# The opening warm-up matmuls on TensorE, extended with reduced-precision products of several widths

A Trainium2 kernel in raw Bass, reviewed for correctness before it was run.

## The reference

~~~python
import math, functools
import jax, jax.numpy as jnp
from jax import lax
import numpy as np
D_MODEL = 1024
BATCH = 1
SEQ = 512
DEPTH = 1
DEC_BATCH = 8
DEC_SEQ = 1
PAST_LEN = 2048
PAGE_SIZE = 128
DA_HEADS = D_MODEL // 256
DA_QK = 64
DA_V = 2 * DA_QK
DA_QCOLS = DA_HEADS * 2 * DA_QK
DA_COLS = 2 * DA_QCOLS + DA_HEADS * DA_V
DA_SCALE = DA_QK ** -0.5
RW_DIM = D_MODEL // 2
RW_HEAD = 64
RW_HEADS = RW_DIM // RW_HEAD
RW_W_LORA = 64
RW_A_LORA = 64
RW_G_LORA = 128
RW_PROJ = 3 * RW_DIM + RW_W_LORA + RW_A_LORA + RW_G_LORA
RW_GN_EPS = 64e-5
IN_COLS = DA_COLS + RW_PROJ
MIX_WIDTH = DA_HEADS * DA_V + RW_DIM
D_FF = ((8 * D_MODEL // 3 + 127) // 128) * 128
ROPE_THETA = 10000.0
QBLOCK = 128
ALPHA = (2 * DEPTH) ** 0.25
BETA = (8 * DEPTH) ** -0.25
LN_EPS = 1e-5
NEG = -1e30
kernel_name = 'hymba_diffattn_rwkv7_macaron_deepnorm_step'
def _layernorm(x, g, b):
    xf = x.astype(jnp.float32)
    mu = jnp.mean(xf, -1, keepdims=True)
    var = jnp.mean(jnp.square(xf - mu), -1, keepdims=True)
    return ((xf - mu) * lax.rsqrt(var + LN_EPS) * g + b).astype(x.dtype)
def _swiglu(x, w_gu, w_down):
    gate, up = jnp.split(x @ w_gu, 2, axis=-1)
    return (jax.nn.silu(gate) * up) @ w_down
def _rope(x, pos):
    half = DA_QK // 2
    inv = ROPE_THETA ** (-jnp.arange(half, dtype=jnp.float32) / half)
    ang = pos.astype(jnp.float32)[:, None] * inv[None, :]
    cos = jnp.cos(ang)[None, :, None, None, :]
    sin = jnp.sin(ang)[None, :, None, None, :]
    xf = x.astype(jnp.float32)
    x1, x2 = xf[..., :half], xf[..., half:]
    return jnp.concatenate([x1 * cos - x2 * sin, x2 * cos + x1 * sin], -1).astype(x.dtype)
def _diff_weights(logits, lam):
    p = jax.nn.softmax(logits, axis=-1)
    return p[:, :, 0] - lam * p[:, :, 1]
def _attn_prompt(q, k, v, lam):
    B, S = q.shape[0], q.shape[1]
    nb = S // QBLOCK
    qb = jnp.swapaxes(q.reshape(B, nb, QBLOCK, DA_HEADS, 2, DA_QK), 0, 1)
    kpos = jnp.arange(S)
    def one(args):
        q_blk, i = args
        qpos = i * QBLOCK + jnp.arange(QBLOCK)
        logits = jnp.einsum('bqhmd,bkhmd->bhmqk', q_blk, k,
                            preferred_element_type=jnp.float32) * DA_SCALE
        logits = jnp.where(kpos[None, :] <= qpos[:, None], logits, NEG)
        attn = _diff_weights(logits, lam).astype(v.dtype)
        return jnp.einsum('bhqk,bkhe->bqhe', attn, v)
    out = lax.map(one, (qb, jnp.arange(nb)))
    return jnp.swapaxes(out, 0, 1).reshape(B, S, DA_HEADS, DA_V)
def _attn_sample(q, k, v, lam, k_past, v_past):
    T = q.shape[1]
    P = k_past.shape[1]
    lp = jnp.einsum('bqhmd,bkhmd->bhmqk', q, k_past, preferred_element_type=jnp.float32)
    ln = jnp.einsum('bqhmd,bkhmd->bhmqk', q, k, preferred_element_type=jnp.float32)
    ln = jnp.where(jnp.tril(jnp.ones((T, T), dtype=bool)), ln, NEG)
    logits = jnp.concatenate([lp, ln], axis=-1) * DA_SCALE
    attn = _diff_weights(logits, lam).astype(v.dtype)
    return (jnp.einsum('bhqk,bkhe->bqhe', attn[..., :P], v_past)
            + jnp.einsum('bhqk,bkhe->bqhe', attn[..., P:], v))
def _rwkv7(prw, shift, wkv, p):
    B, T, _ = prw.shape
    dt = prw.dtype
    prev = jnp.concatenate([shift.astype(dt), prw[:, :-1]], axis=1)
    xm = (prw + (prev - prw) * p['rw_mu']).astype(jnp.float32)
    o1, o2, o3 = RW_DIM, 2 * RW_DIM, 3 * RW_DIM
    o4 = o3 + RW_W_LORA
    o5 = o4 + RW_A_LORA
    r, k, v = xm[..., :o1], xm[..., o1:o2], xm[..., o2:o3]
    xw, xa, xg = xm[..., o3:o4], xm[..., o4:o5], xm[..., o5:]
    w_log = -jax.nn.softplus(-(p['rw_w0'] + jnp.tanh(xw) @ p['rw_w2'])) - 0.5
    decay = jnp.exp(-jnp.exp(w_log))
    a = jax.nn.sigmoid(p['rw_a0'] + xa @ p['rw_a2'])
    g = jax.nn.sigmoid(xg) @ p['rw_g2']
    hs = (B, T, RW_HEADS, RW_HEAD)
    kk = (k * p['rw_k_k']).reshape(hs)
    kk = kk / jnp.maximum(jnp.sqrt(jnp.sum(kk * kk, -1, keepdims=True)), 1e-12)
    k = k * (1.0 + (a - 1.0) * p['rw_k_a'])
    r, k, v, decay, a = [t.reshape(hs) for t in (r, k, v, decay, a)]
    b = kk * a
    xs = tuple(jnp.swapaxes(t, 0, 1) for t in (r, decay, k, v, kk, b))
    def step(S, inp):
        r_t, w_t, k_t, v_t, kk_t, b_t = inp
        sa = jnp.einsum('bhvk,bhk->bhv', S, -kk_t)
        S = (S * w_t[:, :, None, :] + sa[..., None] * b_t[:, :, None, :]
             + v_t[..., None] * k_t[:, :, None, :])
        return S, jnp.einsum('bhvk,bhk->bhv', S, r_t)
    S_fin, o = lax.scan(step, wkv.astype(jnp.float32), xs)
    o = jnp.swapaxes(o, 0, 1)
    mu = jnp.mean(o, -1, keepdims=True)
    var = jnp.mean(jnp.square(o - mu), -1, keepdims=True)
    o = ((o - mu) * lax.rsqrt(var + RW_GN_EPS) * p['rw_lnx_g'].reshape(RW_HEADS, RW_HEAD)
         + p['rw_lnx_b'].reshape(RW_HEADS, RW_HEAD))
    o = o + jnp.sum(r * k * p['rw_r_k'], -1, keepdims=True) * v
    o = o.reshape(B, T, RW_DIM) * g
    return o.astype(dt), S_fin.astype(wkv.dtype), prw[:, -1:]
def _layer(x, p, lam_init, positions, attn_fn, shift, wkv):
    B, T, _ = x.shape
    h = _layernorm(ALPHA * x + 0.5 * _swiglu(x, p['ffa_w_gu'], p['ffa_w_down']),
                   p['ln1_g'], p['ln1_b'])
    proj = h @ p['w_in']
    q = _rope(proj[..., :DA_QCOLS].reshape(B, T, DA_HEADS, 2, DA_QK), positions)
    k = _rope(proj[..., DA_QCOLS:2 * DA_QCOLS].reshape(B, T, DA_HEADS, 2, DA_QK), positions)
    v = proj[..., 2 * DA_QCOLS:DA_COLS].reshape(B, T, DA_HEADS, DA_V)
    prw = proj[..., DA_COLS:]
    lq1, lk1 = p['da_lq1'].astype(jnp.float32), p['da_lk1'].astype(jnp.float32)
    lq2, lk2 = p['da_lq2'].astype(jnp.float32), p['da_lk2'].astype(jnp.float32)
    lam = jnp.exp(jnp.sum(lq1 * lk1)) - jnp.exp(jnp.sum(lq2 * lk2)) + lam_init
    o_da = attn_fn(q, k, v, lam).astype(jnp.float32)
    o_da = (o_da * lax.rsqrt(jnp.mean(o_da * o_da, -1, keepdims=True) + LN_EPS)
            * p['da_subln_g'] * (1.0 - lam_init))
    o_rw, wkv_new, shift_new = _rwkv7(prw, shift, wkv, p)
    mix = jnp.concatenate([o_da.reshape(B, T, DA_HEADS * DA_V).astype(x.dtype), o_rw],
                          axis=-1) @ p['w_out']
    h = _layernorm(ALPHA * h + mix, p['ln2_g'], p['ln2_b'])
    y = _layernorm(ALPHA * h + 0.5 * _swiglu(h, p['ffb_w_gu'], p['ffb_w_down']),
                   p['ln3_g'], p['ln3_b'])
    return y, k.reshape(B, T, DA_HEADS, 2 * DA_QK), v, wkv_new, shift_new
def setup_inputs(seed: int = 0) -> dict:
    key = jax.random.key(seed)
    ks = iter(jax.random.split(key, 64))
    def nrm(shape, scale):
        return jax.random.normal(next(ks), shape, jnp.float32) * scale
    n_pages = PAST_LEN // PAGE_SIZE
    n_used = DEC_BATCH * n_pages
    n_pool = n_used + max(1, n_used // 4)
    page_table = jax.random.permutation(next(ks), n_pool)[:n_used].reshape(
        DEC_BATCH, n_pages).astype(jnp.int32)
    col_scale = jnp.concatenate([
        jnp.ones((2 * DA_QCOLS,), jnp.float32),
        jnp.full((DA_HEADS * DA_V,), BETA, jnp.float32),
        jnp.ones((2 * RW_DIM,), jnp.float32),
        jnp.full((RW_DIM,), BETA, jnp.float32),
        jnp.ones((RW_W_LORA + RW_A_LORA + RW_G_LORA,), jnp.float32)])
    L = DEPTH
    return {
        'x_prompt': nrm((BATCH, SEQ, D_MODEL), 1.0),
        'x_sample': nrm((DEC_BATCH, DEC_SEQ, D_MODEL), 1.0),
        'cache_k': nrm((L, n_pool, PAGE_SIZE, DA_HEADS, 2 * DA_QK), 1.0),
        'cache_v': nrm((L, n_pool, PAGE_SIZE, DA_HEADS, DA_V), BETA),
        'state_wkv': nrm((L, DEC_BATCH, RW_HEADS, RW_HEAD, RW_HEAD), 0.5),
        'state_shift': nrm((L, DEC_BATCH, 1, RW_PROJ), 1.0),
        'page_table': page_table,
        'ffa_w_gu': nrm((L, D_MODEL, 2 * D_FF), D_MODEL ** -0.5),
        'ffa_w_down': nrm((L, D_FF, D_MODEL), BETA * D_FF ** -0.5),
        'ffb_w_gu': nrm((L, D_MODEL, 2 * D_FF), D_MODEL ** -0.5),
        'ffb_w_down': nrm((L, D_FF, D_MODEL), BETA * D_FF ** -0.5),
        'ln1_g': 1.0 + nrm((L, D_MODEL), 0.05),
        'ln1_b': nrm((L, D_MODEL), 0.01),
        'ln2_g': 1.0 + nrm((L, D_MODEL), 0.05),
        'ln2_b': nrm((L, D_MODEL), 0.01),
        'ln3_g': 1.0 + nrm((L, D_MODEL), 0.05),
        'ln3_b': nrm((L, D_MODEL), 0.01),
        'w_in': nrm((L, D_MODEL, IN_COLS), D_MODEL ** -0.5) * col_scale,
        'w_out': nrm((L, MIX_WIDTH, D_MODEL), BETA * MIX_WIDTH ** -0.5),
        'da_lq1': nrm((L, DA_QK), 0.1),
        'da_lk1': nrm((L, DA_QK), 0.1),
        'da_lq2': nrm((L, DA_QK), 0.1),
        'da_lk2': nrm((L, DA_QK), 0.1),
        'da_subln_g': 1.0 + nrm((L, DA_V), 0.05),
        'rw_mu': jax.random.uniform(next(ks), (L, RW_PROJ), jnp.float32),
        'rw_w0': jax.random.uniform(next(ks), (L, RW_DIM), jnp.float32, -5.0, 0.5),
        'rw_w2': nrm((L, RW_W_LORA, RW_DIM), 0.5 * RW_W_LORA ** -0.5),
        'rw_a0': nrm((L, RW_DIM), 0.1),
        'rw_a2': nrm((L, RW_A_LORA, RW_DIM), RW_A_LORA ** -0.5),
        'rw_g2': nrm((L, RW_G_LORA, RW_DIM), RW_G_LORA ** -0.5),
        'rw_k_k': 0.85 + nrm((L, RW_DIM), 0.05),
        'rw_k_a': 1.0 + nrm((L, RW_DIM), 0.05),
        'rw_r_k': nrm((L, RW_HEADS, RW_HEAD), 0.1),
        'rw_lnx_g': 1.0 + nrm((L, RW_DIM), 0.05),
        'rw_lnx_b': nrm((L, RW_DIM), 0.01),
    }
def reference(x_prompt, x_sample, cache_k, cache_v, state_wkv, state_shift, page_table,
              ffa_w_gu, ffa_w_down, ffb_w_gu, ffb_w_down,
              ln1_g, ln1_b, ln2_g, ln2_b, ln3_g, ln3_b,
              w_in, w_out, da_lq1, da_lk1, da_lq2, da_lk2, da_subln_g,
              rw_mu, rw_w0, rw_w2, rw_a0, rw_a2, rw_g2, rw_k_k, rw_k_a, rw_r_k,
              rw_lnx_g, rw_lnx_b):
    B, S, _ = x_prompt.shape
    DB, T, _ = x_sample.shape
    n_pages = page_table.shape[1]
    past = n_pages * PAGE_SIZE
    pos_prompt = jnp.arange(S)
    pos_sample = past + jnp.arange(T)
    y_prompt, y_sample = x_prompt, x_sample
    kp_l, vp_l, wp_l, sp_l, ks_l, vs_l, ws_l, ss_l = [], [], [], [], [], [], [], []
    for l in range(DEPTH):
        p = dict(ffa_w_gu=ffa_w_gu[l], ffa_w_down=ffa_w_down[l],
                 ffb_w_gu=ffb_w_gu[l], ffb_w_down=ffb_w_down[l],
                 ln1_g=ln1_g[l], ln1_b=ln1_b[l], ln2_g=ln2_g[l], ln2_b=ln2_b[l],
                 ln3_g=ln3_g[l], ln3_b=ln3_b[l], w_in=w_in[l], w_out=w_out[l],
                 da_lq1=da_lq1[l], da_lk1=da_lk1[l], da_lq2=da_lq2[l], da_lk2=da_lk2[l],
                 da_subln_g=da_subln_g[l], rw_mu=rw_mu[l], rw_w0=rw_w0[l],
                 rw_w2=rw_w2[l], rw_a0=rw_a0[l], rw_a2=rw_a2[l], rw_g2=rw_g2[l],
                 rw_k_k=rw_k_k[l], rw_k_a=rw_k_a[l], rw_r_k=rw_r_k[l],
                 rw_lnx_g=rw_lnx_g[l], rw_lnx_b=rw_lnx_b[l])
        lam_init = 0.8 - 0.6 * math.exp(-0.3 * l)
        shift0 = jnp.zeros((B, 1, RW_PROJ), x_prompt.dtype)
        wkv0 = jnp.zeros((B, RW_HEADS, RW_HEAD, RW_HEAD), x_prompt.dtype)
        y_prompt, kp, vp, wp, sp = _layer(y_prompt, p, lam_init, pos_prompt,
                                          _attn_prompt, shift0, wkv0)
        k_past = cache_k[l][page_table].reshape(DB, past, DA_HEADS, 2, DA_QK)
        v_past = cache_v[l][page_table].reshape(DB, past, DA_HEADS, DA_V)
        attn_fn = functools.partial(_attn_sample, k_past=k_past, v_past=v_past)
        y_sample, ks, vs, ws, ss = _layer(y_sample, p, lam_init, pos_sample, attn_fn,
                                          state_shift[l], state_wkv[l])
        kp_l.append(kp); vp_l.append(vp); wp_l.append(wp); sp_l.append(sp)
        ks_l.append(ks); vs_l.append(vs); ws_l.append(ws); ss_l.append(ss)
    k_prompt = jnp.stack(kp_l)
    v_prompt = jnp.stack(vp_l)
    wkv_prompt = jnp.stack(wp_l)
    shift_prompt = jnp.stack(sp_l)
    k_sample = jnp.stack(ks_l)
    v_sample = jnp.stack(vs_l)
    wkv_sample = jnp.stack(ws_l)
    shift_sample = jnp.stack(ss_l)
    return (y_prompt, y_sample, k_prompt, v_prompt, wkv_prompt, shift_prompt,
            k_sample, v_sample, wkv_sample, shift_sample)
_drawn_inputs = setup_inputs
def setup_inputs(seed=0):
    import zlib
    import numpy as np
    out = dict(_drawn_inputs(seed))
    spreads = {}
    factors = {'ln2_b': 5.68,
     'ln3_b': 5.719,
     'da_lq1': 8.0,
     'da_lk1': 8.0,
     'da_lq2': 6.845,
     'da_lk2': 8.0,
     'da_subln_g': 3.812,
     'rw_lnx_g': 6.495,
     'rw_lnx_b': 56.115}
    for name, (base, spread) in spreads.items():
        noise = np.random.default_rng([zlib.crc32(name.encode()), seed]).standard_normal(out[name].shape)
        drawn = base * np.exp(spread * noise) if base else spread * noise
        out[name] = __import__('jax').numpy.asarray(drawn.astype(out[name].dtype))
    for name, factor in factors.items():
        out[name] = (out[name] * factor).astype(out[name].dtype)
    return out
~~~

## The kernel before

This version passed the check below.

Parts that the change does not touch are left out, as marked.

~~~python
import math
import numpy as np
import concourse.bass as bass
from concourse import mybir
from contextlib import ExitStack
P = 128
D_MODEL, SEQ, DEC = 1024, 512, 8
TOK = SEQ + DEC
HALF = TOK // 2
DC = D_MODEL // P
D_FF = 2816
FC = D_FF // P
DA_HEADS, DA_QK = 4, 64
RW_DIM, RW_PROJ = 512, 1792
RC = RW_PROJ // P
IN_CHUNKS = 3 * DA_HEADS + RC
PAST, PAGE = 2048, 128
PAGES = PAST // PAGE
POOL = 160
ALPHA = 2 ** 0.25
LN_EPS = 1e-5
GN_EPS = 64e-5
LAM_INIT = 0.8 - 0.6 * math.exp(-0.0)
SCALE = DA_QK ** -0.5
NEG = -2.0 ** 99
CH = 64
NCH = SEQ // CH
LEVELS = (1, 2, 4, 8, 16, 32)
GROUPS = (7, 7, 8)
GROUP_AT = (0, 7, 14)
PLAIN = (4, 4)
C_ID, C_SWAP, C_HEAD, C_CENTER = (P * n for n in range(4))
C_STRICT, C_INCL, C_LOW1, C_UNIT = (P * 4 + CH * n for n in range(4))
C_LEV = C_UNIT + CH
C_KEEP = C_LEV + CH * (len(LEVELS) - 1)
NCONST = C_KEEP + CH
L_CAUSAL, L_ROWS, L_PICK, L_SIGN = 0, P, P + 64, P + 96
NLATE = L_SIGN + 2
V_LN = 0
V_SUB = V_LN + 6 * DC
V_MU = V_SUB + 1
V_PAIR = V_MU + RC
V_PICK = V_PAIR + 28
NVEC = V_PICK + 4
GROUP, RING_GROUPS = 4, 2
QUARTERS = PAGES // GROUP
# ... lines 47 to 74 left out
class Sevens:
    ORDER = (1, 6, 7, 5, 2, 4, 3)
# ... lines 77 to 92 left out
PAIR_BODY = [(0, DC, (0, 1), True, True), (0, DC, (2, 3), True, True)]
IN_BODY = [(0, DC, (0, 1), True, True), (0, DC, (0, 1), True, True)]
DOWN_BODY = [[(0, n, (0, 1), True, True), (0, n, (2, 3), True, True)] for n in GROUPS]
# ... lines 96 to 98 left out
def layer(nc, x_in, gu_a, down_a, w_in, w_out, gu_b, down_b, consts, vecs, lams, lora, g2,
          cache_k, cache_v, pages, state_in, shift_in,
          y_out, k_out, v_out, wkv_out, shift_out, wkv_s_out):
    f32, f32r, i32 = mybir.dt.float32, mybir.dt.float32r, mybir.dt.int32
    ALU, ACT, AX = mybir.AluOpType, mybir.ActivationFunctionType, mybir.AxisListType
    LATE_RING = (2, 3, 0, 1)
# ... lines 105 to 120 left out
    STAGES = (up_a, *(x for two in zip(sevens_a, downs_a) for x in two), inp_head, inp, inp_tail, outp, up_b,
              *(x for two in zip(sevens_b, downs_b) for x in two))
    hi_dram = nc.dram_tensor("trunk_hi", (P, DC, TOK), f32, kind="Internal").ap()
    lo_dram = nc.dram_tensor("trunk_lo", (P, DC, TOK), f32, kind="Internal").ap()
    gates_dram = nc.dram_tensor("early_gates", (4, P, TOK), f32, kind="Internal").ap()
    ctx = ExitStack()
    with ctx:
        def sb(name, shape, dt=f32, to=ctx):
            return to.enter_context(nc.sbuf_tensor(name, shape, dt))
        def sem(name):
            return ctx.enter_context(nc.semaphore(name))
        BANKS = ctx.enter_context(nc.psum_tensor("banks", [P, 8, 512], f32))
        acc = [BANKS[:, 2 * n:2 * n + 2, :] for n in range(4)]
        trunk = ExitStack()
        XH = sb("x_hi", [P, DC, TOK], f32r, trunk)
        XL = sb("x_lo", [P, DC, TOK], f32r, trunk)
        RAW = [sb(f"weights_raw{n}", [P, DC, 2 * P], f32, trunk) for n in range(2)]
        OPEN_HI, OPEN_LO = (sb(n, [P, 8, 4 * P], f32r, trunk) for n in ("weights_hi", "weights_lo"))
        WH, WL = ([x[:, 2 * n:2 * n + 2, :].rearrange("p a (k n) -> p (a k) n", n=P) for n in range(4)] for x in (OPEN_HI, OPEN_LO))
        SUMS = [sb("summed_weights0", [P, 4, 4 * P], f32, trunk)]
        trunk.close()
        mixing = ExitStack()
        PP = [sb(f"inverse{u}", [P, 2, 256], f32, mixing)[:, :, :] for u in range(2)]
        DG = [sb(f"state_added{u}", [P, SEQ], f32, mixing)[:, :] for u in range(2)]
        ST = [sb(f"decode_state{u}", [P, SEQ], f32, mixing) for u in range(2)]
        PD, VB = (sb(n, [P, SEQ], f32, mixing)[:, :] for n in ("state_products", "value_blocks"))
        VT = sb("values_turned", [P, SEQ], f32, mixing)[:, :]
        OT = [sb(f"group_out{u}", [P, TOK], f32, mixing)[:, :] for u in range(2)]
        LATE = sb("late_constants", [P, NLATE], f32, mixing)
        MASKS = LATE[:, L_CAUSAL:L_CAUSAL + P].bitcast(mybir.dt.bfloat16)
        CW, WO, SM8 = (sb(n, [P, w], f32, mixing) for n, w in (("weight_columns", 64), ("own_weights", 64), ("own_values", 32)))
        AT = sb("weights_turned", [P, 4, SEQ], f32, mixing)
        PR = [[sb(f"map{m}{u}", [P, SEQ], f32, mixing)[:, :] for m in range(2)] for u in range(2)]
        TT, MT, RKT, PT, YY, TKK, TV = (
            [sb(f"{n}{u}", [P, 2, 256], f32, mixing)[:, :, :] for u in range(2)]
            for n in ("t_turned", "m_turned", "rk_turned", "inverse_turned", "level_y", "tokens_k", "tokens_v"))
        UA, BR = ([sb(f"{n}{u}", [P, 2, SEQ], f32, mixing) for u in range(2)] for n in ("uv_tokens_a", "tokens_b_rb_turned"))
        UV, TA, TB, RBT = ([x[u][:, n, :].rearrange("p (h m) -> p h m", h=2) for u in range(2)] for x in (UA, BR) for n in range(2))
        mixing.close()
        region = sb("first_region", [P, 4 * max((22 + 7 + 4 + 2 + 2 + 2) * SEQ + 2 * TOK + NLATE + 160, 2 * DC * TOK + 12 * DC * P + 16 * P)], mybir.dt.uint8)
        Y = sb("y_sum", [P, DC, TOK])
        SCR = sb("scratch", [P, 6, TOK])
        VEC = sb("feature_vectors", [P, NVEC])
        MEAN = sb("mean_weights", [P, P])
        EPS = sb("epsilons", [P, 6])
        COS, SIN = Y[:, 0, :], Y[:, 1, :]
        ffn = ExitStack()
        HH = sb("hidden_hi", [P, max(GROUPS), TOK], f32r, ffn)
        HL = sb("hidden_lo", [P, max(GROUPS), TOK], f32r, ffn)
        XSH = sb("x_sums_hi", [P, 4, 4, HALF], f32r, ffn)
        whole_sums = ExitStack()
        XS = sb("x_sums", [P, 4, 4, HALF], f32, whole_sums)
        whole_sums.close()
        XSL = sb("x_sums_lo", [P, 4, 4, HALF], f32r, ffn)
        MORE_HI, MORE_LO = (sb(n, [P, 7, 4 * P], f32r, ffn) for n in ("more_weights_hi", "more_weights_lo"))
# ... lines 176 to 180 left out
        MIXED = sb("mixed_parts", [P, IN_CHUNKS, TOK], f32r, mixed)
        sb("mixed_gap", [P, NCONST + RING_GROUPS * GROUP * 512 + 4 * P], f32, mixed)
        MIXED_EARLY = sb("mixed_early", [P, 4, TOK], f32r, mixed)
        mixed.close()
        PROJ = sb("projected", [P, IN_CHUNKS, TOK])
        CONST = sb("constants", [P, NCONST])
        PG = [sb(f"cache_pages{n}", [P, GROUP, 512]) for n in range(RING_GROUPS)]
        LORA = sb("lora_weights", [P, 4, P])
        LG2 = LORA
        FEATURES = sb("features", [P, 4 * TOK])
        FB, FK = ([FEATURES[:, SEQ * (2 * n + u):SEQ * (2 * n + u + 1)] for u in range(2)] for n in range(2))
        RARAR = sb("receptances_and_keys", [P, 6, SEQ])
        FA, FR = ([RARAR[:, n, :] for n in at] for at in ((2, 3), (0, 1, 4, 5)))
        FAR = [RARAR[:, i:i + 3:2, :] for i in range(4)]
# ... lines 195 to 199 left out
        MH = Chunks([MIXED[:, c, :] for c in range(8, 12)] + [MIXED_EARLY[:, 0, :], MIXED_EARLY[:, 1, :], MIXED[:, 0, :], MIXED[:, 1, :]])
        ML = Chunks([MIXED[:, c, :] for c in (2, 3, 6, 7)] + [MIXED_EARLY[:, 2, :], MIXED_EARLY[:, 3, :], MIXED[:, 4, :], MIXED[:, 5, :]])
        FACTOR = Y[:, 7, :]
        LAM = sb("lambda", [P, 8])
        SHIFT, SHROWS = sb("shift_rows", [P, RC, DEC]), sb("last_rows", [P, RC, DEC + 1])
        KEPT, KEPT_KA = sb("kept_share", [P, RC]), sb("kept_key", [P, 4])
        TABLE = sb("page_ids", [1, DEC * PAGES], i32)
        SM = sb("decode_small", [P, 16])
        QZ = sb("query_columns", [P, DA_HEADS, DEC, 32])
        WZ = QZ[:, :, :, :].rearrange("p h b c -> p (h b c)").rearrange("p (n c) -> p n c", c=64)
        SMP = sb("prompt_small", [P, 16])
        GAIN = sb("gains", [P, 4, NCH])
        STEP = sb("step_columns", [P, 4, 3, DEC])
        LAMV = FA[0]
        GS = (SCR[:, 2, :], SCR[:, 3, :])
        GROUP_STAT = SCR[:, 5, 0:HALF]
        ZERO = SCR[:, 4, 0:P]
# ... lines 217 to 225 left out
        X_PARTS = ((0, 1), (1, 2), (2, 4), (4, 6), (6, 8))
# ... lines 227 to 235 left out
        def accv(s):
            return acc[s][:, :, 0:HALF]
        def raw_room(sp, block):
            if block < 2:
# ... lines 240 to 252 left out
        HALVES = [RAW[0][:, 4 * n:4 * n + 4, :].rearrange("p k (a n) -> p (k a) n", n=P) for n in range(2)]
# ... lines 254 to 282 left out
        def multiply_slab(pe, pr, i, k, hi, lo, ready=None, order=None, inside=None, part=None):
# ... lines 284 to 289 left out
            for t in tiles:
# ... lines 291 to 296 left out
                for n, (w, x) in enumerate(((WH, hi), (WH, lo), (WL, hi))):
                    for a in range(2):
                        mm = nc.tensor.matmul(acc[s][:, a, 0:HALF], w[slot][:, t, :],
                                              x[:, k0 + t, HALF * a:HALF * a + HALF],
                                              start=begins and t == tiles[0] and n == 0,
                                              stop=ends and t == tiles[-1] and n == 2)
            mm.then_inc(slab_used, 1)
        def multiply_woven(pe, slabs, seq, hi, lo, ready, begun=None):
            order, seen = begun or ([], {})
            for n, (k, t) in enumerate(seq):
# ... lines 307 to 317 left out
                for m, (w, x) in enumerate(((WH, hi), (WH, lo), (WL, hi))):
                    for a in range(2):
                        mm = nc.tensor.matmul(acc[s][:, a, 0:HALF], w[slot][:, t, :], x[:, t, HALF * a:HALF * a + HALF],
                                              start=seen[k] == 1 and m == 0, stop=seen[k] == nk and m == 2)
                if seen[k] == nk:
# ... lines 323 to 329 left out
        SUM_AT = {"first": 3, "last": 5}
        PART_N = {"outer": 1, "first": 2, "last": 3}
        COMBINE = {"second": 1, "third": 2, "ends": 3, "gates": 4, "hidden": 5}
        X_STEP = ({("sum", 0): 1, ("sum", 1): 2, ("sum", 2): 3, ("sum", 3): 4, ("low", 1): 5, ("low", 2): 6, ("low", 0): 7, ("low", 3): 8},
                  {(what, n): 4 * (what == "low") + n + 1 for what in ("sum", "low") for n in range(4)})
        X_PASS = ({1: 1, 2: 2, 0: 3, 3: 4}, {0: 1, 1: 2, 2: 3, 3: 4})
        WEIGHT_AT = {4: 0, 1: 1, 2: 2, 5: 3, 6: 4, 7: 5, 3: 6}
        BANK_OF = {1: 0, 6: 1, 7: 2, 5: 3, 4: 4, 2: 5, 3: 6}
        X_SUM = {5: 0, 6: 1, 7: 2, 4: 3}
        X_PIECES = ((0, 0), (1, 0), (2, 0), (0, 1), (1, 1), (2, 1), (3, None), (4, None), (5, None), (6, None), (7, None))
        HI, LO = (OPEN_HI, MORE_HI), (OPEN_LO, MORE_LO)
# ... lines 341 to 344 left out
        def product_bank(which):
            n = BANK_OF[which]
            return acc[n // 2][:, n % 2, 0:HALF]
        def sums_of(sv, j):
            return SUMS[j % 2]
# ... lines 350 to 357 left out
        SPANS = SCR[:, :, :].rearrange("p a (b n) -> p (a b) n", n=HALF)
# ... lines 359 to 363 left out
        SECOND, THIRD, FIRST, END, LAST_UP = range(5)
# ... lines 365 to 414 left out
        def outer_sums_vector(dve, sv, j):
            dve.wait_ge(raw_ready[sv.raw_slot(j)], sv.raw_count(j))
            raw, to = raw_quarters(sv, j), sums_of(sv, j)
            two = to[:, :, :].rearrange("p (a b) n -> p a b n", b=2)[:, :, 0, :]
            nc.vector.tensor_tensor(two, raw[:, 0:2, :], raw[:, 3:4, :].broadcast_to([P, 2, 4 * P]), ALU.add).then_inc(g("summed"), 1)
            dve.wait_ge(g("summed"), 3 * sv.pair(j) + 1)
            nc.vector.tensor_tensor(to[:, 1, :], to[:, 0, :], raw[:, 1, :], ALU.add).then_inc(g("summed"), 1)
# ... lines 422 to 457 left out
        PART_OF = {1: "outer", 2: "outer", 4: "outer", 5: "first", 6: "first", 7: "last", 3: "last"}
        DRAINED_BY = {6: "second", 7: "third", 5: "ends", 2: "gates", 4: "gates", 3: "gates"}
# ... lines 460 to 485 left out
        def ends_vector(dve, sv, j):
            dve.wait_ge(g("product"), sv.done(j, 5))
            dve.wait_ge(g("combined"), combined_at(sv, j, "third"))
            nc.vector.tensor_tensor(scratch(j, END, 2), acc[1][:, 1:2, 0:HALF].broadcast_to([P, 2, HALF]), scratch(j, SECOND, 2),
                                    ALU.add).then_inc(g("combined"), 1)
        def gates_vector(dve, sv, j):
# ... lines 492 to 705 left out
        NORMED = (downs_a[-1], outp, downs_b[-1])
        def set_of(n, s):
            return (s + 2) % 4 if n == 1 else s
        QUART = TOK // 4
# ... lines 710 to 719 left out
        EIGHTH = TOK // 8
        def folded(m, h):
            return SCR[:, 1 + m // 4, QUART * (m % 4) + EIGHTH * h:QUART * (m % 4) + EIGHTH * h + EIGHTH]
        FOLD = 384
        def folded_half_tensor(out, x, h, start, stop):
            for q in range(4):
                t = HALF * h + EIGHTH * q
                mm = nc.tensor.matmul(out[32 * q:32 * q + 32, :], MEAN[:, 0:32], x[:, t:t + EIGHTH], start=start, stop=stop)
            return mm
        def variance_bank(n, h):
            return acc[set_of(n, 0)][:, h, 0:EIGHTH]
        def shift_bank(n, h):
            return acc[set_of(n, 1)][:, h, FOLD:FOLD + EIGHTH]
        def spread_half_tensor(out, m, h):
            for q in range(4):
                pick = VEC[:, V_PICK + q:V_PICK + q + 1].broadcast_to([P, P])
                mm = nc.tensor.matmul(out[:, h, EIGHTH * q:EIGHTH * q + EIGHTH], pick, folded(m, h), start=True, stop=True)
            return mm
        def first_mean_tensor(pe, n):
            for c in (0, 2):
                was_summed(pe, n, c)
            for a in range(2):
                mm = nc.tensor.matmul(acc[set_of(n, 2)][:, a, 0:HALF], MEAN[:, :], Y[:, 0, HALF * a:HALF * a + HALF], start=True, stop=True)
            mm.then_inc(g("first_mean"), 1)
        def first_mean_scalar(act, n):
# ... lines 745 to 773 left out
        def last_centre_vector(dve, n, h):
# ... lines 775 to 777 left out
            if h:
                dve.wait_ge(slab_used, NORMED[n].slab(1, last_slab(n, DC - 1)) + 1)
                nc.vector.tensor_tensor(out, acc[s][:, h, 0:HALF], out, ALU.add).then_inc(acc_free[s], 1)
            else:
                dve.wait_ge(g("last_half"), n + 1)
                nc.vector.tensor_tensor(out, acc[s][:, h, 0:HALF], out, ALU.add).then_inc(g("last_half_centred"), 1)
        def square_scalar(act, n, c):
            centred(act, n, c)
# ... lines 786 to 815 left out
        def shift_spread_tensor(pe, n, h):
            pe.wait_ge(g("shift_copied"), 2 * n + h + 1)
            spread_half_tensor(acc[set_of(n, 1)], 4, h).then_inc(g("shift_spread"), 1)
        def inverse_spread_tensor(pe, n, h):
            pe.wait_ge(rstd_done, 2 * n + h + 1)
            spread_half_tensor(acc[set_of(n, 2)], 3, h).then_inc(g("inverse_spread"), 1)
        def last_slab_tensor(pe, pr, n, hi, lo):
            k = pr.slabs - 1
# ... lines 824 to 828 left out
            for a in range(2):
                for t in range(nk):
                    for m, (w, x) in enumerate(((WH, hi), (WH, lo), (WL, hi))):
                        mm = nc.tensor.matmul(acc[s][:, a, 0:HALF], w[slot][:, t, :], x[:, k0 + t, HALF * a:HALF * a + HALF],
                                              start=begins and t == 0 and m == 0, stop=t == nk - 1 and m == 2)
                    if t == nk - 1:
# ... lines 835 to 910 left out
        POOL_SHIFTS = (2, 4, 6)
        PARTS = X_PIECES
        LAST_PARTS = ((0, 0), (1, 0), (0, 1), (1, 1), (2, None), (3, None), (4, None), (5, None), (6, None), (7, None))
        LAST_TAKEN = ((0, 0), (1, 0), (0, 1), (1, 1), (3, None), (5, None), (7, None))
        def piece(t, c, h):
            return t[:, c, :] if h is None else t[:, c, HALF * h:HALF * h + HALF]
        def in_banks(s, h):
            return accv(s) if h is None else acc[s][:, h, 0:HALF]
        def by_bank(x, h):
            return halves(x) if h is None else x
# ... lines 921 to 927 left out
        def shift_out_scalar(act, n, h):
            act.wait_ge(g("shift_spread"), 2 * n + h + 1)
            nc.scalar.activation(piece(SCR, 0, h), acc[set_of(n, 1)][:, h, 0:HALF], ACT.Copy).then_inc(g("shift_out"), 1)
        def inverse_out_scalar(act, n, h):
            act.wait_ge(g("inverse_spread"), 2 * n + h + 1)
            nc.scalar.activation(piece(SCR, 5, h), acc[set_of(n, 2)][:, h, 0:HALF], ACT.Copy).then_inc(g("inverse_out"), 1)
        def biased_scalar(act, n, e):
            c, h = (LAST_PARTS if n == 2 else PARTS)[e]
# ... lines 936 to 1045 left out
        def multiply_halved(pe, pr, n):
# ... lines 1047 to 1049 left out
            def matmul(k, c, h, m):
                w, x = ((WH, XH), (WL, XH), (WH, XL))[m]
                s = pr.body[k // 2][2][k % 2]
                return nc.tensor.matmul(acc[s][:, h, 0:HALF], w[pr.slot(0, k)][:, c, :], x[:, c, HALF * h:HALF * h + HALF],
                                        start=c == 0 and m == 0, stop=c == DC - 1 and m == 2)
            def high(k, c, h):
# ... lines 1056 to 1115 left out
        def bank(n):
            return acc[n // 2][:, n % 2, :]
        def pv(i, n):
            c = V_PAIR + 7 * i + n
# ... lines 1120 to 1123 left out
        ORDER = ((0, 1), (2, 3), (24, 25), (4, 5), (6, 7), (16, 17), (12, 13), (20, 21), (8, 9), (10, 11),
                 (18, 19), (14, 15), (22, 23))
        CHUNK = [c for two in ORDER for c in two]
        N_IN = len(CHUNK)
        SHIFTED = [c for c in CHUNK if c >= 12]
# ... lines 1129 to 1143 left out
        OPENED_AT = {1: (("tokB", 2), ("tokK", 2)), 2: (("tokV", 2), ("tokA", 2)), 3: (("tokB", 3), ("tokK", 3)),
                     4: (("tokV", 3), ("tokA", 3)), 5: (("T+R", 2),), 6: (("T+R", 3),), 7: (("M+R", 2),),
                     "before": (("T", 2), ("T", 3)), "behind": (("M+R", 3),)}
        UV_LEVELS = (3, 4)
# ... lines 1148 to 1226 left out
        N_LEVELS = len(LEVELS) - 1
        JOBS = ring_order()
        JOB_AT = {name: n for n, (name, _, _) in enumerate(JOBS)}
        READER = {name: reader for name, reader, _ in JOBS}
        READS, FIRST_BANK, BEFORE = {}, {}, {}
# ... lines 1232 to 1262 left out
        def two_banks(name):
            return acc[FIRST_BANK[name] // 2]
        def wide(name):
            return two_banks(name)[:, :, 0:HALF]
# ... lines 1267 to 1272 left out
        def masked(c):
            return const(c, CH).unsqueeze(1).unsqueeze(1).broadcast_to([P, 2, 4, CH])
        def level_mask(l):
            return masked(C_LEV + CH * l)
        LW, AG, KN, CUM, DD, E1 = (SCR[:, n, :] for n in range(6))
        OWN_BANK, DECODE_BANK, TURN_BANK = 6, 7, 6
        KAPPA = math.exp(-0.5)
# ... lines 1280 to 1290 left out
        def unfolded_tensor(out, u, x):
            for n, h in ((0, 0), (1, 1), (0, 1), (1, 0)):
                at = 64 * n + 32 * u
                pick = CONST[at:at + 32, C_ID + at + 16 * h:C_ID + at + 16 * h + 1].broadcast_to([32, 64])
                mm = nc.tensor.matmul(out[64 * h:64 * h + 64, n, 0:HALF], pick, x[at:at + 32, 0:HALF], start=True, stop=True)
            return mm
        def half_lora_tensor(i, h):
            for part in range(2):
                rows = slice(64 * part, 64 * part + 64)
                mm = nc.tensor.matmul(acc[2][:, part, 0:HALF], LORA[rows, i, :], PROJ[rows, 24, HALF * h:HALF * h + HALF],
                                      start=True, stop=True)
            mm.then_inc(g("lora_done"), 1)
        HALF_AT = {12: (0, 0), 13: (0, 1), 14: (2, 0), 16: (2, 1), 17: (3, 0), 18: (1, 0), 19: (1, 1), 20: (3, 1)}
        HALF_ORDER = list(HALF_AT.values())
        EARLY_ROWS = (0, 1, 4, 5)
        KEYS_INVERSE = Y[:, 1, 0:HALF]
        def half_done(eng, half):
            eng.wait_ge(g("lora_done"), HALF_ORDER.index(half) + 1)
        def half_free(pe, j):
            if j == 12:
# ... lines 1311 to 1315 left out
            else:
                pe.wait_ge(g("lora_read"), HALF_ORDER.index(HALF_AT[j]))
        def half_read(eng, half):
            eng.wait_ge(g("lora_read"), HALF_ORDER.index(half) + 1)
        def lora_gates_scalar(act, half):
            i, h = half
            half_done(act, half)
            if i == 1:
                act.wait_ge(g("step_columns"), 1)
            if i >= 2:
                act.wait_ge(g("roped"), 8)
            for part in range(2):
                to = Y[:, EARLY_ROWS[2 * i - 4 + part], :] if i >= 2 else (LW, AG)[part]
                ins = nc.scalar.activation(to[:, HALF * h:HALF * h + HALF], acc[2][:, part, 0:HALF], ACT.Sigmoid, bias=pv(i, part))
            ins.then_inc(g("lora_read"), 1)
        def early_gate_out(act, n):
# ... lines 1332 to 1337 left out
        def early_keys_tensor(pe):
            pe.wait_ge(g("keys_normed"), 2)
            pe.wait_ge(g("early_squares"), 2)
            folded_tensor(acc[2][:, 0, :], (Y[:, 4, :], Y[:, 5, :])).then_inc(g("early_summed"), 1)
        def early_keys_scalar(act):
            act.wait_ge(g("early_summed"), 1)
            nc.scalar.activation(KEYS_INVERSE, acc[2][:, 0, 0:HALF], ACT.Sqrt).then_inc(g("early_normed"), 1)
        def early_keys_vector(dve):
            dve.wait_ge(g("early_normed"), 1)
# ... lines 1347 to 1371 left out
        def exponents_vector(dve, i):
# ... lines 1373 to 1379 left out
            dd = DD[:, 0:SEQ].rearrange("p (c n) -> p c n", n=CH)
            then(nc.vector.tensor_tensor(dd, cum, cum[:, :, CH // 2 - 1:CH // 2].broadcast_to([P, NCH, CH]), ALU.subtract))
            nc.vector.tensor_tensor(GAIN[:, i, 0:NCH - 1].unsqueeze(2), dd[:, 0:NCH - 1, CH - 1:CH],
                                    cum[:, 1:NCH, CH // 2 - 1:CH // 2], ALU.add)
            then(nc.vector.tensor_copy(GAIN[:, i, NCH - 1:NCH].unsqueeze(2), dd[:, NCH - 1:NCH, CH - 1:CH]))
            nc.vector.tensor_tensor(CUM[:, 0:SEQ], DD[:, 0:SEQ], LW[:, 0:SEQ], ALU.subtract).then_inc(g("exponents"), 1)
        def scan_vector(dve, i, half):
            dve.wait_ge(g("gates"), i + 1)
            for c in range(4 * half, 4 * half + 4):
                at = slice(CH * c, CH * c + CH)
                ins = nc.vector.tensor_tensor_scan(CUM[:, at], const(C_KEEP, CH), LW[:, at], 0.0, ALU.mult, ALU.add)
            ins.then_inc(g("scanned"), 1)
        def exponents_pool(pool, i):
# ... lines 1393 to 1395 left out
            dd = DD[:, 0:SEQ].rearrange("p (c n) -> p c n", n=CH)
            then(pool.tensor_tensor(dd, cum, cum[:, :, CH // 2 - 1:CH // 2].broadcast_to([P, NCH, CH]), ALU.subtract))
            pool.tensor_tensor(GAIN[:, i, 0:NCH - 1].unsqueeze(2), dd[:, 0:NCH - 1, CH - 1:CH],
                               cum[:, 1:NCH, CH // 2 - 1:CH // 2], ALU.add)
# ... lines 1400 to 1462 left out
        def drain_scalar(act, j):
# ... lines 1464 to 1469 left out
            else:
                act.wait_ge(g("vectors_set"), 1)
                nc.scalar.activation(halves(pj(c)), accv(s), ACT.Copy, scale=KEPT[:, c - 12:c - 11])
                nc.scalar.activation(SHROWS[:, c - 12, :], acc[s][:, 1, HALF - DEC - 1:HALF], ACT.Copy).then_inc(g("dblock"), 1)
        def shift_vector(dve, j):
            s, c = slab_set(j), CHUNK[j]
            mu, out, raw = VEC[:, V_MU + c - 12:V_MU + c - 11], pj(c), acc[s]
            dve.wait_ge(g("dblock"), SHIFTED.index(c) + 1)
            for o, b, w in ((1, 0, HALF - 1), (HALF + 1, 1, SEQ - HALF - 1)):
# ... lines 1479 to 1483 left out
        def vectors_vector(dve):
# ... lines 1485 to 1489 left out
            then(nc.vector.tensor_tensor(SHIFT[:, :, :], SHIFT[:, :, :],
                                         VEC[:, V_MU:V_MU + RC].unsqueeze(2).broadcast_to([P, RC, DEC]), ALU.mult))
            dve.wait_ge(g("lams_in"), 16)
            nc.vector.tensor_tensor(LAMV[:, 0:64], LAMV[:, 0:64], LAMV[:, 64:128], ALU.mult)
# ... lines 1494 to 1499 left out
        def input_tensor(pe):
            pe_groups = 0
            for j in range(N_IN):
# ... lines 1503 to 1512 left out
                if j in (15, 21):
                    pe.wait_ge(g("keys_squared"), j // 21 + 1)
                    half_read(pe, HALF_AT[j - 1])
                    summed_tensor(acc[2], const(C_HEAD), KN).then_inc(g("keys_summed"), 1)
                if j >= 10:
                    if j == 10:
# ... lines 1519 to 1588 left out
        N_GROUPS = QUARTERS * DEC
        LOGITS = Y[:, :, :].rearrange("p (x c) n -> p x c n", x=2)[:, :, 2:4, 0:SEQ]
        def logits(q):
            return LOGITS[:, q // 2, q % 2, :]
        VALUE_GROUPS = 5
        LATE_SLOT = 4
# ... lines 1595 to 1684 left out
        def decode_weights_tensor(pe, r):
# ... lines 1686 to 1695 left out
            pe.wait_ge(g("weights_out"), 2)
            nc.tensor.matmul(bank(DECODE_BANK)[:, 0:64], MEAN[:, :], WO[:, :], start=True, stop=True).then_inc(g("own_spread"), 1)
            pe.wait_ge(g("own_out"), 1)
            pe.wait_ge(g("zeros_set"), 1)
# ... lines 1700 to 1715 left out
        OV = VT
# ... lines 1717 to 1740 left out
        QT_TILES = SEQ // P
        LAST_TICK = 11
# ... lines 1743 to 1823 left out
        def attention_max_vector(dve, t, a, b):
            if logits_at(t, a, b):
                i, qt = logits_at(t, a, b)
                dve.wait_ge(g("logits"), 4 * i + qt + 1)
                nc.vector.reduce_max(small(qt, 0, 2), acc[2][:, :, 0:P * (qt + 1)], AX.X, negate=True).then_inc(g("max_neg"), 1)
        def attention_sums_vector(dve, t, a, b):
            if logits_at(t, a, b):
# ... lines 1831 to 1922 left out
        LEVEL_GROUPS = ((0, 0, 0, 0, 0, 0, 0, 0, 0, 0), (0, 1, 1, 1, 1, 1, 1, 1, 0, 0))
# ... lines 1924 to 2075 left out
        def chain_tensor(pe, two, nxt):
            a, b = two
            for n in range(1, NCH):
# ... lines 2079 to 2090 left out
                if nxt and n in (4, 5):
                    pe.wait_ge(g("d_max"), 1)
                    nc.tensor.matmul(bank(DECODE_BANK), MEAN[:, :], MEAN[:, 0:1].broadcast_to([P, 512]), start=True, stop=True)
                if n == 4:
                    step_tensor(pe, b, 2)
# ... lines 2096 to 2285 left out
        def per_key(x):
            return x.unsqueeze(2).broadcast_to([P, DEC, CH])
        UNIT = const(C_UNIT, CH).unsqueeze(1).broadcast_to([P, DEC, CH])
        def step_begin_pool(pool, i):
# ... lines 2290 to 2439 left out
        def solve_vector(dve, two, nxt):
# ... lines 2441 to 2456 left out
            for i in two:
                name = ("D", i)
                take(dve, name)
                gain = GAIN[:, i, :].rearrange("p (j q) -> p q j", q=2).unsqueeze(3).broadcast_to([P, 2, 4, CH])
                was_read(nc.vector.tensor_tensor(by_parity(DG[i % 2][:, :]), heads(two_banks(name)[:, :, 0:256]), gain, ALU.mult), name)
        def chain_vector(dve, two, nxt):
# ... lines 2463 to 2532 left out
        RMS = SCR[:, 4, 0:SEQ]
        RMS_SQUARES = [SCR[:, n, 0:SEQ] for n in (2, 3, 4, 5)]
        RMS_BANK = 4
        SPREAD_BANKS = (5, TURN_BANK, RMS_BANK, 5)
# ... lines 2537 to 2542 left out
        def rms_tensor(pe):
            for i in range(DA_HEADS):
                pe.wait_ge(g("m_squared"), i + 1)
                for q in range(4):
                    mm = nc.tensor.matmul(bank(RMS_BANK)[32 * q:32 * q + 32, P * i:P * i + P], MEAN[:, 0:32],
                                          RMS_SQUARES[i][:, P * q:P * q + P], start=True, stop=True)
            mm.then_inc(g("m_summed"), 1)
# ... lines 2550 to 2556 left out
        def rms_spread_tensor(pe, i):
# ... lines 2558 to 2561 left out
            for q in range(4):
                pick = VEC[:, V_PICK + q:V_PICK + q + 1].broadcast_to([P, P])
                mm = nc.tensor.matmul(bank(SPREAD_BANKS[i])[:, P * q:P * q + P], pick, RMS[:, P * i:P * i + P], start=True, stop=True)
            mm.then_inc(g("m_spread"), 1)
# ... lines 2566 to 2575 left out
        def request_squares_tensor(pe):
            name = ("request_squares", 0)
            pe.wait_ge(g("d_squared"), 1)
            ring_free(pe, name)
            ring_full(nc.tensor.matmul(one(name)[:, 0:32], MEAN[:, :], SM8[:, :], start=True, stop=True))
        def request_scale_vector(dve):
            was_taken(dve, ("request_squares", 0))
# ... lines 2583 to 2719 left out
        def _(pool):
            pool.memset(MEAN[:, :], 1.0 / D_MODEL).then_inc(consts_set, 1)
            for n, e in enumerate((4 * LN_EPS, LN_EPS, 4 * LN_EPS, GN_EPS, LN_EPS)):
                pool.memset(EPS[:, n:n + 1], e).then_inc(consts_set, 1)
# ... lines 2724 to 2731 left out
            for n, (c0, c1) in enumerate(X_PARTS):
                act.dma_start(Y[:, c0:c1, :], x_in[:, c0:c1, :]).then_inc(x_loaded[n], 16)
            act.wait_ge(consts_set, 6)
            nc.scalar.activation(EPS[:, 5:6], EPS[:, 0:1], ACT.Copy)
            for c in range(DC):
                for n, (c0, _) in enumerate(X_PARTS):
                    if c == c0:
                        act.wait_ge(x_loaded[n], 16)
                nc.scalar.activation(XH[:, c, :], Y[:, c, :], ACT.Copy).then_inc(x_hi, 1)
                if c == 0:
                    act.wait_ge(g("first_raw"), 16)
                    nc.scalar.activation(WH[up_a.slot(0, 0)], HALVES[0], ACT.Copy).then_inc(split_hi, 1)
            act.wait_ge(raw_ready[0], 16)
            nc.scalar.activation(WH[up_a.slot(0, 1)], HALVES[1], ACT.Copy).then_inc(split_hi, 1)
            for k in range(2, 4):
                split_high(act, up_a, 0, k)
            act.wait_ge(tables_in, 16)
            feed_forward_scalar(act, up_a, 0, sevens_a, downs_a)
            out_scalar(act, downs_a[-1], 0, inp_head)
            norm_scalar(act, 0, inp_head)
            input_scalar(act)
            phase_scalar(act, 0, 1, (), (2, 3))
            phase_scalar(act, 2, 3, (0, 1), ())
            last_scalar(act)
            out_scalar(act, outp, 1, up_b)
            norm_scalar(act, 1, up_b, True)
            plain_x_scalar(act, len(X_PIECES) - 1)
            feed_forward_scalar(act, up_b, 1, sevens_b, downs_b)
            out_scalar(act, downs_b[-1], 2)
            norm_scalar(act, 2)
        @block.vector
        def _(dve):
            for c in range(DC):
                dve.wait_ge(x_hi, c + 1)
                nc.vector.tensor_tensor(XL[:, c, :], Y[:, c, :], XH[:, c, :].bitcast(f32),
                                        ALU.subtract).then_inc(x_ready, 1)
                if c == 0:
                    first_low(dve, 0)
            first_low(dve, 1)
            for k in range(2, 4):
                split_low(dve, up_a, 0, k)
            dve.wait_ge(tables_in, 16)
            feed_forward_vector(dve, up_a, 0, sevens_a, downs_a)
            out_vector(dve, downs_a[-1], 0, 2 * ALPHA, inp_head)
            norm_vector(dve, 0, inp_head)
            input_vector(dve)
            phase_vector(dve, 0, 1, (), (2, 3))
            phase_vector(dve, 2, 3, (0, 1), ())
            last_vector(dve)
            restored_vector(dve, ALPHA)
            out_vector(dve, outp, 1, ALPHA, up_b)
            norm_vector(dve, 1, up_b)
            feed_forward_vector(dve, up_b, 1, sevens_b, downs_b)
            out_vector(dve, downs_b[-1], 2, 2 * ALPHA)
            last_norm_vector(dve, 2)
        @block.tensor
        def _(pe):
            pe.wait_ge(consts_set, 6)
            for n in range(6):
                nc.tensor.matmul(acc[3][:, n % 2, :], MEAN[:, :], MEAN[:, 0:1].broadcast_to([P, 512]), start=True, stop=True)
            multiply(pe, up_a, 0, XH, XL, (x_ready, 0))
            for i in range(1, up_a.times):
                multiply(pe, up_a, i, XH, XL)
            feed_forward_tensor(pe, 0, sevens_a, downs_a)
            input_tensor(pe)
            phase_tensor(pe, 0, 1, (), (2, 3))
            phase_tensor(pe, 2, 3, (0, 1), ())
            last_tensor(pe)
            out_tensor(pe, outp, 1, MH, ML)
            multiply_halved(pe, up_b, 1)
            for i in range(1, up_b.times):
                multiply(pe, up_b, i, XH, XL)
            feed_forward_tensor(pe, 1, sevens_b, downs_b)
            norm_tensor(pe, 2)
def constants():
    a = np.arange(P)
    t, s = a[None, :], a[:, None]
    head = t // CH == s // CH
    u, v = np.arange(CH)[None, :], s % CH
    b, h = np.arange(64) // 8, np.arange(64) % 8
    rows = (s // 32 == h % 4) & (s % 32 // 2 == b) & (h // 4 == b % 2) & (s % 32 < 16)
    b, h = np.arange(32) % 8, np.arange(32) // 8
    pick = (s // 32 == b // 2) & (s % 32 == 4 * (b % 2) + h)
    sign = np.concatenate([s % 2 == 0, s % 2 == 1], 1)
    out = [t == s,
           (t // 64 == s // 64) & ((t % 64 + 32) % 64 == s % 64),
           head,
           (t == s) - head / CH,
           v < u, v <= u, (v % 2 == 1) & (u == v - 1), u == v]
    for n in LEVELS[1:]:
        out.append(((v // n) % 2 == 1) & (u // n == v // n - 1))
    keep = np.broadcast_to(np.arange(CH) != 0, (P, CH))
    half = DA_QK // 2
    inv = np.float32(10000.0) ** (-np.arange(half, dtype=np.float32) / np.float32(half))
    pos = np.concatenate([np.arange(SEQ), np.full(DEC, PAST)]).astype(np.float32)
    ang = (pos[:, None] * inv.astype(np.float32)[None, :]).astype(np.float32).T
    cos = np.tile(np.cos(ang), (4, 1))
    sin = np.concatenate([-np.sin(ang), np.sin(ang)] * 2, 0)
    masks = np.concatenate([np.where(s < t, NEG, 0.0), t == s], 1).astype(np.float32).view(np.uint32) >> 16
    masks = np.ascontiguousarray(masks.astype(np.uint16)).view(np.float32)
    return np.concatenate([np.asarray(x, np.float32) for x in (*out, keep, masks, rows, pick, sign, cos, sin)], 1)
def kernel(**a):
    import concourse.bacc as bacc
    from concourse.bass_utils import run_bass_kernel_spmd
    def fm(v, n):
        return v.reshape(n, P).T
    x = np.concatenate([a["x_prompt"][0], a["x_sample"][:, 0]], 0).T.reshape(DC, P, TOK).transpose(1, 0, 2)
    def by_pair(w):
        return w[0].reshape(DC, P, -1, 2 * P).transpose(2, 1, 0, 3).reshape(-1, P, DC * 2 * P)
    def gate_up(w, plain):
        whole = w[0].reshape(DC, P, 2, FC // 2, 2 * P).transpose(3, 2, 1, 0, 4).reshape(FC, P, DC * 2 * P)
        v = w[0].reshape(2, 4, P, 2, FC, P).transpose(4, 2, 3, 0, 1, 5)
        quarters = np.stack([v[:, :, g, h] for g, h in ((1, 1), (0, 0), (0, 1), (1, 0))], 2).reshape(FC, P, DC * 2 * P)
        return np.concatenate([whole[:plain], quarters[plain:]], 0)
    first_up = gate_up(a["ffa_w_gu"], PLAIN[0]).copy()
    first_up[0] = first_up[0].reshape(P, DC, 2, P).transpose(0, 2, 1, 3).reshape(P, -1)
# ... lines 2848 to 2858 left out
    ins = {
        "x": x, "gate_up_a": first_up, "down_a": down(a["ffa_w_down"]), "w_in": by_pair(a["w_in"]),
        "w_out": by_pair(a["w_out"]), "gate_up_b": gate_up(a["ffb_w_gu"], PLAIN[1]), "down_b": down(a["ffb_w_down"]),
        "constants": constants(), "vectors": np.concatenate(cols, 1), "lambdas": np.broadcast_to(lam, (P, 256)),
        "lora": lora, "g2": a["rw_g2"][0],
        "cache_k": a["cache_k"][0].transpose(0, 3, 2, 1).reshape(POOL, P, 512), "cache_v": a["cache_v"][0].reshape(POOL, PAGE, 512),
# ... lines 2865 to 2871 left out
    t = [nc.dram_tensor(f"in_{n}", v.shape, mybir.dt.from_np(v.dtype), kind="ExternalInput").ap() for n, v in ins.items()]
    o = [nc.dram_tensor(f"out_{n}", s, mybir.dt.float32, kind="ExternalOutput").ap() for n, s in outs.items()]
# ... lines 2874 to 2885 left out
~~~

## The change

Before the first gate/up multiplication, TensorE runs discarded products of the constant `MEAN` matrix into `acc[3]`. The change shortens the float32 burst from six to four matmuls and adds `opening_products`. That function runs float32r products at six widths from 260 to 512, then float32r products with a 64-column stationary operand, then bfloat16 products. All of them read `MEAN` through bitcasts, so no new buffer or semaphore is needed, and the first real products overwrite the results in the columns that they use.

~~~diff
--- before.py
+++ after.py
@@ -2783,13 +2783,23 @@
             norm_vector(dve, 1, up_b)
             feed_forward_vector(dve, up_b, 1, sevens_b, downs_b)
             out_vector(dve, downs_b[-1], 2, 2 * ALPHA)
             last_norm_vector(dve, 2)
+        def opening_products(pe):
+            reduced, half = MEAN[:, :].bitcast(f32r), MEAN[:, :].bitcast(mybir.dt.bfloat16)
+            for width in (260, 280, 300, 346, 390, 512):
+                for n in range(8):
+                    nc.tensor.matmul(acc[3][:, n % 2, 0:width], reduced, reduced[:, 0:1].broadcast_to([P, width]), start=True, stop=True)
+            for n in range(8):
+                nc.tensor.matmul(acc[3][0:64, n % 2, 0:260], reduced[:, 0:64], reduced[:, 0:1].broadcast_to([P, 260]), start=True, stop=True)
+            for n in range(8):
+                nc.tensor.matmul(acc[3][:, n % 2, 0:260], half[:, 0:P], half[:, 0:1].broadcast_to([P, 260]), start=True, stop=True)
         @block.tensor
         def _(pe):
             pe.wait_ge(consts_set, 6)
-            for n in range(6):
+            for n in range(4):
                 nc.tensor.matmul(acc[3][:, n % 2, :], MEAN[:, :], MEAN[:, 0:1].broadcast_to([P, 512]), start=True, stop=True)
+            opening_products(pe)
             multiply(pe, up_a, 0, XH, XL, (x_ready, 0))
             for i in range(1, up_a.times):
                 multiply(pe, up_a, i, XH, XL)
             feed_forward_tensor(pe, 0, sevens_a, downs_a)
~~~

## The check

The check is the build for the chip, then a run in the instruction-level simulator with its race detector on. The run must end, and the outputs must be finite and agree with the reference within bounds. The ways it can end:

A. it passes
B. a data race: two accesses to the same memory (SBUF, PSUM or DRAM) that nothing orders, a PSUM bank conflict among them
C. a semaphore race: a wait that different increments can meet, or an increment or clear that is not ordered with a wait and can change what the wait sees
D. deadlock or hang: instructions wait on each other for ever, whether the build finds the cycle, the simulator stops, or the run times out
E. NaN or inf turns up in an output or on the way
F. wrong values: finite, but they differ from the reference by more than the check allows
G. a read of memory that was never written or still holds another tile's data, or an access out of bounds
H. the build refuses the kernel: no space, an operand or instruction that the hardware rules do not allow, or a check of the builder such as low-precision accumulation
I. the chip stops the program with an error

## The review, before the run

**Ordering on MEAN.** GpSimd writes it once: `pool.memset(MEAN[:, :], 1.0 / D_MODEL).then_inc(consts_set, 1)`. Five `EPS` memsets follow, each adding one, so `consts_set` reaches 6. TensorE waits with `pe.wait_ge(consts_set, 6)` before the first product, so every increment is needed and the memset is complete. No shown line rewrites `MEAN`. The new reads have the same ordering as the old ones.

**PSUM banks.** `acc[3]` is banks 6 and 7. All 68 opening products (4 + 48 + 8 + 8) are issued by TensorE, ahead of `multiply(pe, up_a, 0, ...)` on the same engine. The old code put six products in the same banks, so no new reader or foreign writer appears. Widths reach 512 float32 columns, exactly one 2 KiB bank.

**Accumulation state.** Each opening product has `start=True, stop=True`, so no group stays open. The 64-partition outputs only narrow what is written. The real slabs begin with `start=begins and t == tiles[0] and n == 0`, so earlier contents are not added.

**Semaphores.** The new matmuls carry no `then_inc` and no wait. `slab_used`, `x_ready`, `split_hi` and the acc counts therefore keep their values. TensorE reaches `multiply` later, but nobody waits on the opening products, so no cycle can form.

**Shapes and scope.** `reduced` is [128, 128], and `reduced[:, 0:64]` with output `acc[3][0:64, n % 2, 0:260]` agrees at M = 64. All widths are even. `half` is [128, 256], and `half[:, 0:P]` covers float32 columns 0 to 63, all written. `f32r` and `P` are in scope, and the function is defined before use.

**Numerics.** 1/1024 is 0x3A800000. Its bfloat16 halves are 0x0000 and 0x3A80, both finite. The discarded products reach no output.

**Operand rules for float32r.** This place deserves the least trust. In the visible code every operand of the split-precision matmuls lives in a tensor declared `f32r`: `XH`, `XL`, `OPEN_HI`, `OPEN_LO`, `MORE_HI`, `MORE_LO`, `HH`, `HL`, `XSH`, `XSL`, `MIXED`, `MIXED_EARLY`. The visible writers of these write through the f32r type, for example `nc.scalar.activation(XH[:, c, :], Y[:, c, :], ACT.Copy)` and the subtraction into `XL`. Raw weights arrive as `f32` in `RAW` and are copied into `WH`. The only visible cast across this boundary goes the other way, `XH[:, c, :].bitcast(f32)` for a Vector read.

`DMA: Bandwidth & Descriptors` in the Trainium skill says a float32r source is read as float32, so a float32r destination always counts as a cast. The type therefore marks data converted on write, not merely another view.

`MEAN` breaks that pattern. It is declared by `sb("mean_weights", [P, P])` as float32, its only visible producer is a float32 memset, and `MEAN[:, :].bitcast(f32r)` hands it unconverted to the matmul. That 1/1024 needs no rounding does not help if the builder judges by the producer's dtype. A static check that float32r operands come from float32r writers would refuse all 56 new float32r products.

The float32r moving operand is also a zero-step broadcast, `reduced[:, 0:1].broadcast_to([P, width])`. The visible float32r matmuls stream contiguous columns, so this form is unproven too. The zero-step form is proven only for float32. No shown line closes either suspicion.

The bfloat16 products are less doubtful. `MASKS` is already a bfloat16 bitcast of a float32 tensor, though its use is not shown.

Chances: A 0.38, B 0.01, C 0.01, D 0.01, E 0.01, F 0.01, G 0.01, H 0.55, I 0.01.

Forecast: H

## The result

The version passed the check. It also gave the right result on a Trainium2 chip.

## An earlier try

An earlier version of this change was refused by the build:

~~~text
AssertionError: Matmult output 0 (banks): the access pattern [[4096, 128], [0, 2], [1, 239]] ([step, count] pairs, steps in elements) names some elements more than once. No semaphore wait can go between two writes of one instruction, and bass does not define which of them stays (an accumulating DMA loses additions). Name each element once, or split the instruction into several, each waiting for the one before to complete.
  line 2886, in kernel: layer(nc, *t, *o)
  line 2787, in layer: @block.tensor
  line 2800, in _: nc.tensor.matmul(two, MR, MR[:, 0:1].broadcast_to([P, 2, 239]) , start=True, stop=True)
~~~

From that version to this one:

~~~diff
--- before.py
+++ after.py
@@ -2778,35 +2778,33 @@
             phase_vector(dve, 0, 1, (), (2, 3))
             phase_vector(dve, 2, 3, (0, 1), ())
             last_vector(dve)
             restored_vector(dve, ALPHA)
             out_vector(dve, outp, 1, ALPHA, up_b)
             norm_vector(dve, 1, up_b)
             feed_forward_vector(dve, up_b, 1, sevens_b, downs_b)
             out_vector(dve, downs_b[-1], 2, 2 * ALPHA)
             last_norm_vector(dve, 2)
+        def opening_products(pe):
+            reduced, half = MEAN[:, :].bitcast(f32r), MEAN[:, :].bitcast(mybir.dt.bfloat16)
+            for width in (260, 280, 300, 346, 390, 512):
+                for n in range(8):
+                    nc.tensor.matmul(acc[3][:, n % 2, 0:width], reduced, reduced[:, 0:1].broadcast_to([P, width]), start=True, stop=True)
+            for n in range(8):
+                nc.tensor.matmul(acc[3][0:64, n % 2, 0:260], reduced[:, 0:64], reduced[:, 0:1].broadcast_to([P, 260]), start=True, stop=True)
+            for n in range(8):
+                nc.tensor.matmul(acc[3][:, n % 2, 0:260], half[:, 0:P], half[:, 0:1].broadcast_to([P, 260]), start=True, stop=True)
         @block.tensor
         def _(pe):
             pe.wait_ge(consts_set, 6)
-            for n in range(6):
+            for n in range(4):
                 nc.tensor.matmul(acc[3][:, n % 2, :], MEAN[:, :], MEAN[:, 0:1].broadcast_to([P, 512]), start=True, stop=True)
-            MR = MEAN[:, :].bitcast(f32r)
-            def moving(n):
-                return MR[:, 0:1].broadcast_to([P, n])
-            for w in (260, 300, 346, 390, 512):
-                for n in range(8):
-                    nc.tensor.matmul(acc[3][:, n % 2, 0:w], MR, moving(w), start=True, stop=True)
-            two = acc[3][:, 0:1, 0:239].broadcast_to([P, 2, 239])
-            for n in range(8):
-                nc.tensor.matmul(two, MR, MR[:, 0:1].broadcast_to([P, 2, 239]) , start=True, stop=True)
-            MB = MEAN[:, :].bitcast(mybir.dt.bfloat16)
-            for n in range(8):
-                nc.tensor.matmul(acc[3][:, n % 2, 0:260], MB[:, 0:P], MB[:, 0:1].broadcast_to([P, 260]), start=True, stop=True)
+            opening_products(pe)
             multiply(pe, up_a, 0, XH, XL, (x_ready, 0))
             for i in range(1, up_a.times):
                 multiply(pe, up_a, i, XH, XL)
             feed_forward_tensor(pe, 0, sevens_a, downs_a)
             input_tensor(pe)
             phase_tensor(pe, 0, 1, (), (2, 3))
             phase_tensor(pe, 2, 3, (0, 1), ())
             last_tensor(pe)
             out_tensor(pe, outp, 1, MH, ML)
~~~

## Which parts matter

Each of these was run through the same check:

- the change without its part at lines 2790 to 2792 (from `for n in range(6):`) of the kernel before: passed the check

## Why

The build, the simulator with its race detector and a chip run all accepted this version. Three places carried the risk.

**Reading `MEAN` through another dtype.** `reduced` and `half` are views of bytes that GpSimd fills with `pool.memset(MEAN[:, :], 1.0 / D_MODEL)`. That memset and the five `EPS` memsets each add one to `consts_set`, and TensorE starts with `pe.wait_ge(consts_set, 6)`. All six increments are needed, so the bytes are written before any view reads them. Removing that wait would let the products read `MEAN` unordered with its memset (not run).

The builder took a float32r bitcast of a tensor declared and written as float32. The earlier try points the same way: its refusal came at line 2800. In the code order of that version, the forty float32r matmuls of the loop `for w in (260, 300, 346, 390, 512):` stand before that line, with the same `MR` view and the same zero-step moving operand. The builder had let them through when they were created, and this version's pass settles the later checks.

**The output pattern.** The earlier try stretched the output itself over a zero step with `two = acc[3][:, 0:1, 0:239].broadcast_to([P, 2, 239])`. The message names `[0, 2]` in that pattern, because each element would be written twice by one instruction. In this version every output has unit step inside one bank, such as `acc[3][:, n % 2, 0:width]`, and only the moving operand repeats. Repeated reads were already present in the passing kernel, in `MEAN[:, 0:1].broadcast_to([P, 512])`.

The widest output is 512 float32 columns, which is exactly one 2 KiB bank. A wider one would break the one-bank limit (not run).

**What is left in banks 6 and 7.** The call issues 48 + 8 + 8 products after the loop of four, 68 in all against six before. All are TensorE instructions placed before `multiply(pe, up_a, 0, XH, XL, (x_ready, 0))`, and no other engine waits on them or reads them. Matmuls run in program order, so a later slab always writes after them.

A slab that begins a sum opens with `start=begins and t == tiles[0] and n == 0` for both halves `a`, with a 128-column stationary operand. That clears the `has_written` bits of all four quadrants of each bank, including the two that the 64-row products did not write. The `start=True` of the 64-row products therefore leaves no mixed state for a real sum. Had the call stood after `multiply`, these products could have overwritten sums in `acc[3]` that were not yet drained (not run).

The values are finite in any case. A float32r product sums 128 terms of 2^-20, about 1.2e-4. The bfloat16 halves of 0x3A800000 are 0x0000 and 0x3A80.

The run with the part at lines 2790 to 2792 left out also passed, but it says little. By the line numbers that part covers the loop count and the place of the call. If the call went with it, `opening_products` was defined and never run, so the kernel behaved as before.

The evidence does not settle whether the builder or simulator would object to float32r views of values that need rounding, because 1/1024 is a power of two. Odd float32r widths with a legal output were not run either. No timing is shown.

## On a chip

The chip run reported above gave the right result, so the open question here is small. The PSUM page of the Trainium skill says that the `has_written` bits an earlier kernel left persist; in banks 6 and 7 `start=True` on every opening product and on the first product of a slab that begins a sum removes the dependence. How a float32r view treats float32 values that need rounding on the chip rests on nothing shown.

## The review in hindsight

The forecast was H and the kernel passed. The step that went wrong is "A static check that float32r operands come from float32r writers would refuse all 56 new float32r products". A sentence about casts in DMA was turned into a rule that refuses `MEAN`, a constant filled by a memset. Nothing shown states that rule.

The same sentence says that a float32r source is read as float32, and the kernel itself uses `XH[:, c, :].bitcast(f32)` as a plain reinterpretation of the same four bytes. Both leave a view of float32 bytes open as a matmul operand, even if a write through the type converts. The habit of writing `XH` and `XL` through the float32r type shows how those tensors are produced, not that the build refuses `MEAN`.

The second doubt, the zero-step moving operand, was also weak. `MEAN[:, 0:1].broadcast_to([P, 512])` had passed, and no rule shown separates the dtypes. "No shown line closes either suspicion" was true, but a missing confirmation was given 0.55 without a shown rule behind it.

The rest was sound. The `consts_set` count, the bank and width bounds, the 68 products, the start flags and the halves of 0x3A800000 all agree with the result.

## What to carry to other kernels

When discarded matmuls are added ahead of real work, check at least five things: the wait that covers their source, that no other engine still uses the banks, one bank per output, no output element named twice, and a start flag that covers every quadrant in the first real product. A zero step is fine on the operand read here, and the builder refuses it on the output. Before forecasting a refusal over a dtype view, find the rule that forbids it; in this kernel a float32r bitcast of a float32 constant built and ran.
